# A change to a kernel

A Trainium2 kernel in Tile for eight cores. Each change is traced through the code before it is run; then its result is given, and at the end why.

## The inputs

From the reference program:

~~~python
D_MODEL = 1024
BATCH = 1
SEQ = 256
DEPTH = 2
D_MIX = D_MODEL
D_A = D_MIX // 4
H_A = 4
HD_A = D_A // H_A
CHUNK = 128
D_B = D_MIX // 2
H_B = 4
DH_B = D_B // (2 * H_B)
D_C = D_MIX // 4
G_C = 4
GD_C = D_C // G_C
POOL_WINDOWS = (2, 4, 8, 16)
D_IN = 2 * D_A + 3 * D_B + D_C
Q_BLOCK = 128
NUM_BUCKETS = 32
MAX_EXACT = NUM_BUCKETS // 2
MAX_DISTANCE = 128
D_FF = 2816
N_EXPERTS = 8
TOP_K = 2
D_FF_EXPERT = 3584
N_DENSE = (DEPTH + 1) // 2
N_MOE = DEPTH // 2
ALPHA = (2 * DEPTH) ** 0.25
BETA = (8 * DEPTH) ** -0.25
EPS = 1e-5
kernel_name = "hybrid_gmlp_diffattn_pool_moe_deepnorm"
F32 = jnp.float32
_drawn_inputs = setup_float32
def setup_float32(seed: int = 0) -> dict:
    key = jax.random.key(0)
    ks = jax.random.split(key, 24)
    nrm = lambda k, shape, sc: jax.random.normal(k, shape, F32) * sc
    return {
        "x": nrm(ks[0], (BATCH, SEQ, D_MODEL), 1.0),
        "w_in": nrm(ks[1], (DEPTH, D_MODEL, D_IN), D_MODEL ** -0.5),
        "w_out": nrm(ks[2], (DEPTH, D_MIX, D_MODEL), BETA * D_MIX ** -0.5),
        "gmlp_ws": nrm(ks[3], (DEPTH, H_A, CHUNK, CHUNK), CHUNK ** -0.5),
        "gmlp_bs": 1.0 + nrm(ks[4], (DEPTH, H_A, CHUNK), 0.02),
        "lam_q1": nrm(ks[5], (DEPTH, DH_B), 0.1),
        "lam_k1": nrm(ks[6], (DEPTH, DH_B), 0.1),
        "lam_q2": nrm(ks[7], (DEPTH, DH_B), 0.1),
        "lam_k2": nrm(ks[8], (DEPTH, DH_B), 0.1),
        "diff_subln_g": 1.0 + nrm(ks[9], (DEPTH, 2 * DH_B), 0.02),
        "rel_bias": nrm(ks[10], (NUM_BUCKETS, H_B), 0.5),
        "pool_w": nrm(ks[11], (DEPTH, G_C, GD_C, GD_C), GD_C ** -0.5),
        "pool_scale": 1.0 + nrm(ks[12], (DEPTH, D_C), 0.1),
        "ln1_g": 1.0 + nrm(ks[13], (DEPTH, D_MODEL), 0.02),
        "ln1_b": nrm(ks[14], (DEPTH, D_MODEL), 0.02),
        "ln2_g": 1.0 + nrm(ks[15], (DEPTH, D_MODEL), 0.02),
        "ln2_b": nrm(ks[16], (DEPTH, D_MODEL), 0.02),
        "ffn_w1": nrm(ks[17], (N_DENSE, D_MODEL, D_FF), D_MODEL ** -0.5),
        "ffn_w3": nrm(ks[18], (N_DENSE, D_MODEL, D_FF), D_MODEL ** -0.5),
        "ffn_w2": nrm(ks[19], (N_DENSE, D_FF, D_MODEL), BETA * D_FF ** -0.5),
        "router_w": nrm(ks[20], (N_MOE, D_MODEL, N_EXPERTS), D_MODEL ** -0.5),
        "moe_w1": nrm(ks[21], (N_MOE, N_EXPERTS, D_MODEL, D_FF_EXPERT), D_MODEL ** -0.5),
        "moe_w3": nrm(ks[22], (N_MOE, N_EXPERTS, D_MODEL, D_FF_EXPERT), D_MODEL ** -0.5),
        "moe_w2": nrm(ks[23], (N_MOE, N_EXPERTS, D_FF_EXPERT, D_MODEL), BETA * D_FF_EXPERT ** -0.5),
    }
def setup_float32(seed=0):
    import zlib
    import numpy as np
    out = dict(_drawn_inputs(seed))
    spreads = {}
    factors = {'gmlp_bs': 26.165, 'lam_q1': 2.706, 'diff_subln_g': 7.128, 'pool_scale': 3.912}
    for name, (base, spread) in spreads.items():
        noise = np.random.default_rng([zlib.crc32(name.encode()), seed]).standard_normal(out[name].shape)
        drawn = base * np.exp(spread * noise) if base else spread * noise
        out[name] = __import__('jax').numpy.asarray(drawn.astype(out[name].dtype))
    for name, factor in factors.items():
        out[name] = (out[name] * factor).astype(out[name].dtype)
    return out
def setup_inputs():
    return {k: jnp.asarray(v).astype(jnp.bfloat16) for k, v in setup_float32(0).items()}
~~~

## The kernel

This version passes the check below.

~~~python
import math
import numpy as np
import ml_dtypes
from concourse import mybir, bass
BF = mybir.dt.bfloat16
F32 = mybir.dt.float32
U32 = mybir.dt.uint32
I32 = mybir.dt.int32
ACT = mybir.ActivationFunctionType
ALU = mybir.AluOpType
AX = mybir.AxisListType
ALPHA = 4.0 ** 0.25
EPS = 1e-5
NEG = -1e30
ALL8 = ("core_a", "core_b", "hbm")
HEAD = ("core_a", "core_b")
GROUPS = [list(range(8))]
PUMP = (0, 4, 11, 4, 10, 4, 99)
def input_shard_spec():
    return {
        "gmlp_ws": (None, HEAD, None, None),
        "gmlp_bs": (None, HEAD, None),
        "rel_bias": (None, HEAD),
        "pool_w": (None, HEAD, None, None),
        "pool_scale": (None, HEAD),
        "ffn_w1": (None, None, ALL8),
        "ffn_w3": (None, None, ALL8),
        "ffn_w2": (None, ALL8, None),
        "moe_w1": (None, None, None, ALL8),
        "moe_w3": (None, None, None, ALL8),
        "moe_w2": (None, None, ALL8, None),
    }
def _bucket(d):
    if d < 16:
        return d
    v = 16 + int(math.log(np.float32(d) / 16) / math.log(128 / 16) * 16)
    return min(v, 31)
def _tables():
    cst = np.zeros((128, 7, 128), np.float32)
    cst[:, 0] = np.eye(128)
    cst[:, 1] = np.eye(128)[::-1]
    cst[:, 2] = 1.0 / 1024
    cst[:, 3] = 1.0 / 128
    cst[:, 4] = np.triu(np.ones((128, 128)), 1)
    cst[:, 5] = 1.0
    cst[:8, 6, 0:8] = np.triu(np.ones((8, 8)), 1)
    cst[:8, 6, 8:16] = np.eye(8)
    oh = np.zeros((2, 33, 2, 256), np.float32)
    for c in range(2):
        for j in range(256):
            d = 127 - j
            oh[c, _bucket(d) if d >= 0 else 32, 0, j] = 1
            d = 255 - j
            oh[c, _bucket(d) if c == 1 else 32, 1, j] = 1
    pm = np.zeros((8, 128, 2, 128), np.float32)
    for pid in range(8):
        h, c = divmod(pid, 2)
        w = (2, 4, 8, 16)[h]
        for t in range(128):
            tg = t + 128 * c
            cnt = min(tg + 1, w)
            for sg in range(tg - cnt + 1, tg + 1):
                if sg >= 128 * c:
                    pm[pid, sg - 128 * c, 0, t] += 1.0 / cnt
                else:
                    pm[pid, sg, 1, t] += 1.0 / cnt
            pm[pid, t, 0, t] -= 1.0
    b = ml_dtypes.bfloat16
    return cst.astype(b), oh.astype(b), pm.astype(b)
def kernel(tc, ins, outs):
    nc = tc.nc
    out = outs[0]
    V, S, T, G, Q = nc.vector, nc.scalar, nc.tensor, nc.gpsimd, nc.sync
    cst_np, oh_np, pm_np = _tables()
    cst_d = nc.inline_tensor(cst_np, "cst_tab")
    oh_d = nc.inline_tensor(oh_np, "oh_tab")
    pm_d = nc.inline_tensor(pm_np, "pm_tab")
    pid = nc.partition_id()
    hh = pid // 2
    cc_ = pid % 2
    from contextlib import ExitStack
    st = ExitStack()
    with st:
        wp = st.enter_context(tc.sbuf_pool(name="wp", bufs=1))
        sp = st.enter_context(tc.sbuf_pool(name="sp", bufs=1))
        EW = 7168 + 4096
        mega = wp.tile([128, 8, EW], BF, name="mega")
        def carve(e, lo, n, pat, **kw):
            return mega[:, e, lo:lo + n].rearrange(pat, **kw)
        early = [0]
        def E(shape, dt=BF):
            n = int(np.prod(shape[1:])) * (2 if dt == F32 else 1)
            lo = early[0]
            early[0] = lo + (n + 15) // 16 * 16
            assert early[0] <= EW
            a = mega[0:shape[0], 7, lo:lo + n]
            if dt == F32:
                a = a.bitcast(F32)
            names = "bcdefg"[:len(shape) - 1]
            return a.rearrange(f"p ({' '.join(names)}) -> p {' '.join(names)}", **dict(zip(names, shape[1:]))) if len(shape) > 2 else a
        wi = [carve(5, 0, 4608, "p (k n) -> p k n", k=8), carve(6, 3072, 4608, "p (k n) -> p k n", k=8)]
        f1 = carve(5, 4608, 2816, "p (k n) -> p k n", k=8)
        f3 = carve(5, 7424, 2816, "p (k n) -> p k n", k=8)
        f2 = carve(6, 0, 3072, "p (k n) -> p k n", k=3)
        wo1 = wp.tile([128, 2, 1024], BF, name="wo1")
        wo = [carve(6, 7680, 2048, "p (k n) -> p k n", k=2), wo1[:]]
        cst = wp.tile([128, 7, 128], BF, name="cst")
        S.dma_start(out=cst[:], in_=cst_d[:, :, :])
        ident, anti, o1024, o128, tri, ones, tri8 = (cst[:, i, :] for i in range(7))
        rel = wp.tile([33, 1], BF, name="rel")
        V.memset(rel[32:33, :], NEG)
        S.dma_start(out=rel[0:32, :], in_=ins["rel_bias"][:, :])
        oh = E([33, 512], BF)
        S.dma_start(out=oh[:], in_=oh_d[bass.ds(cc_, 1), :, :, :].rearrange("o p a b -> (o p) (a b)"))
        x_own = E([128, 1024], BF)
        Q.dma_start(out=x_own[:], in_=ins["x"][0, bass.ds(cc_ * 128, 128), :])
        x_oth = E([128, 1024], BF)
        Q.dma_start(out=x_oth[:], in_=ins["x"][0, bass.ds(128 - cc_ * 128, 128), :])
        GRP = ((0, 128, 512), (128, 128, 1024), (512, 64, 256), (448, 64, 0), (256, 128, 1536), (384, 64, 2048))
        def load_wi(l, lo, hi):
            src = ins["w_in"][l, :, :].rearrange("(k p) n -> p k n", p=128)
            return [Q.dma_start(out=wi[l][:, :, off:off + n], in_=src[:, :, bass.ds(hh * n + base, n)]) for off, n, base in GRP[lo:hi]]
        load_wi(0, 0, 4)
        held = load_wi(0, 4, 6)
        lnrow = E([66, 128], BF)
        for i, n in enumerate(("ln1_g", "ln1_b", "ln2_g", "ln2_b")):
            S.dma_start(out=lnrow[16 * i:16 * i + 16, :], in_=ins[n][:, :].rearrange("l (k p) -> (l k) p", p=128))
        S.dma_start(out=lnrow[64:66, :], in_=ins["diff_subln_g"][:, :])
        lamt = E([1, 4, 128], BF)
        for i, n in enumerate(("lam_q1", "lam_k1", "lam_q2", "lam_k2")):
            G.dma_start(out=lamt[:, i, :], in_=ins[n][:, :].rearrange("l d -> (l d)").rearrange("(o n) -> o n", o=1))
        wsn = E([128, 2, 128], BF)
        S.dma_start(out=wsn[:], in_=ins["gmlp_ws"][:, 0, :, :].rearrange("l t s -> t l s"))
        bsr = E([1, 2, 128], BF)
        G.dma_start(out=bsr[:], in_=ins["gmlp_bs"][:, :, :].rearrange("l o t -> o l t"))
        pm = E([128, 2, 128], BF)
        G.dma_start(out=pm[:], in_=pm_d[bass.ds(pid, 1), :, :, :].rearrange("o p a b -> (o p) a b"))
        pw = E([64, 2, 64], BF)
        G.dma_start(out=pw[:], in_=ins["pool_w"][:, 0, :, :].rearrange("l c d -> c l d"))
        psr = wp.tile([128, 2], BF, name="psr")
        G.dma_start(out=psr[64:128, :], in_=ins["pool_scale"][:, :].rearrange("l d -> d l"))
        def load_wo(l):
            w = ins["w_out"][l, :, :]
            held.append(Q.dma_start(out=wo[l][0:64, 0, :], in_=w[bass.ds(hh * 64, 64), :]))
            held.append(Q.dma_start(out=wo[l][64:128, 0, :], in_=w[bass.ds(hh * 64 + 768, 64), :]))
            held.append(Q.dma_start(out=wo[l][:, 1, :], in_=w[bass.ds(hh * 128 + 256, 128), :]))
        x_tok = E([32, 1024], BF)
        for c in range(2):
            held.append(Q.dma_start(out=x_tok[16 * c:16 * c + 16, :], in_=ins["x"][0, bass.ds(pid * 16 + 128 * c, 16), :]))
        load_wo(0)
        held.append(Q.dma_start(out=f1, in_=ins["ffn_w1"][0, :, :].rearrange("(k p) n -> p k n", p=128)))
        held.append(Q.dma_start(out=f3, in_=ins["ffn_w3"][0, :, :].rearrange("(k p) n -> p k n", p=128)))
        held.append(Q.dma_start(out=f2[:, 0:2, :], in_=ins["ffn_w2"][0, 0:256, :].rearrange("(k p) n -> p k n", p=128)))
        held.append(Q.dma_start(out=f2[0:96, 2, :], in_=ins["ffn_w2"][0, 256:352, :]))
        rw = wp.tile([128, 8, 8], BF, name="rw")
        held.append(Q.dma_start(out=rw[:], in_=ins["router_w"][0, :, :].rearrange("(k p) n -> p k n", p=128)))
        dinfo = mybir.DependencyInfo(mybir.DependencyClass.Sync, mybir.DependencyReason.DATA)
        pending = []
        issued = []
        def pump(n, after=None):
            for i in range(min(n, len(pending))):
                d = pending.pop(0)()
                if after is not None and i < 4:
                    tc.add_manual_dep(d.ins, after.ins.name, dinfo, reason="pace")
                if len(issued) >= 4:
                    tc.add_manual_dep(d.ins, issued[-4].ins.name, dinfo, reason="pace")
                issued.append(d)
        def later(out, in_):
            pending.append(lambda: Q.dma_start(out=out, in_=in_))
        def load_moe(e):
            w13 = carve(e, 0, 7168, "p (k j n) -> p k j n", k=8, j=2)
            for j, n in enumerate(("moe_w1", "moe_w3")):
                src = ins[n][0, e, :, :].rearrange("(k p) n -> p k n", p=128)
                for k in range(0, 8, 4):
                    later(w13[:, k:k + 4, j, :], src[:, k:k + 4, :])
            w2 = mega[:, e, 7168:EW].rearrange("p (k n) -> p k n", k=4)
            later(w2[64:128, 0, :], ins["moe_w2"][0, e, 0:64, :])
            src = ins["moe_w2"][0, e, 64:448, :].rearrange("(k p) n -> p k n", p=128)
            later(w2[:, 3, :], src[:, 2, :])
            later(w2[:, 1:3, :], src[:, 0:2, :])
        src = ins["w_in"][1, :, :].rearrange("(k p) n -> p k n", p=128)
        for off, n, base in (GRP[0], GRP[2], GRP[1], GRP[3]) + GRP[4:]:
            later(wi[1][:, :, off:off + n], src[:, :, bass.ds(hh * n + base, n)])
        src = ins["w_out"][1, :, :]
        later(wo[1][0:64, 0, :], src[bass.ds(hh * 64, 64), :])
        later(wo[1][64:128, 0, :], src[bass.ds(hh * 64 + 768, 64), :])
        later(wo[1][:, 1, :], src[bass.ds(hh * 128 + 256, 128), :])
        for e in range(8):
            load_moe(e)
        burst = iter(PUMP)
        pump(next(burst))
        held += issued
        ps1 = ExitStack()
        pp = ps1.enter_context(tc.psum_pool(name="pp", bufs=2))
        def P(shape, dt=F32, tag="a"):
            return pp.tile(shape, dt, name=f"ps_{tag}", tag=tag)
        onesr = E([1, 128], BF)
        V.memset(onesr[:], 1.0)
        onesf = E([1, 128], F32)
        V.memset(onesf[:], 1.0)
        epst = wp.tile([128, 1], F32, name="epst")
        V.memset(epst[:], EPS)
        junk = wp.tile([1, 8], F32, name="junk")
        nosync = mybir.DependencyInfo(mybir.DependencyClass.NoSync, mybir.DependencyReason.DATA)
        ORDER = {mybir.EngineType.PE, mybir.EngineType.Activation, mybir.EngineType.DVE}
        LI = [0.8 - 0.6 * math.exp(-0.3 * l) for l in range(2)]
        def rsqrt(o, i, bias=None, scale=1.0):
            S.activation(o, i, ACT.Ln, bias=epst[0:o.shape[0]] if bias is None else bias, scale=scale)
            S.activation(o, o, ACT.Exp, scale=-0.5)
        def warm(f, x):
            if f == ACT.Ln:
                S.preload_act_table_set("natural_log_exp_and_others")
                return
            S.activation(junk[0:1, 0:1], x, f, bias=epst[0:1], scale=0.0)
        def silu(t, a):
            S.activation(t, a, ACT.Silu)
        lexp = wp.tile([1, 4], F32, name="lexp")
        nlam = wp.tile([128, 2], F32, name="nlam")
        prm = wp.tile([128, 66], F32, name="prm")
        gq = wp.tile([128, 2], F32, name="gq")
        prm4 = prm[:, 0:64].rearrange("p (n l k) -> p n l k", n=4, l=2)
        psc = wp.tile([128, 2], F32, name="psc")
        wsT = E([128, 2, 128], BF)
        resid = sp.tile([128, 8, 2, 16], F32, name="resid0", tag="xf")
        lneg = wp.tile([1, 2], F32, name="lneg")
        bt = E([128, 2, 128])
        bvec = E([1, 512], BF)
        xT = sp.tile([128, 8, 256], BF, name="xT", tag="xT")
        def turn_x(b, xt):
            for half in range(2):
                pt = P([128, 4, 128], BF, "t")
                for k in range(4):
                    T.transpose(pt[:, k, :], xt[:, (half * 4 + k) * 128:(half * 4 + k + 1) * 128], ident)
                (S.copy if b and half else V.tensor_copy)(out=xT[:, half * 4:half * 4 + 4, b * 128:b * 128 + 128], in_=pt[:])
        def bias_table():
            pb = P([1, 512], F32, "a")
            T.matmul(pb[:], lhsT=rel[:], rhs=oh[:], start=True, stop=True)
            V.tensor_copy(out=bvec[:], in_=pb[:])
            for i in range(2):
                row = bvec[0:1, i * 256:i * 256 + 128]
                d = Q.dma_start(out=bt[:, i, :], in_=bass.AP(row.tensor, row.offset, [list(row.ap[0]), [1, 128], [1, 128]]))
            for h in held:
                tc.add_manual_dep(h.ins, d.ins.name, nosync, reason="bias first")
        lsum = wp.tile([1, 4], F32, name="lsum")
        def lam_sums():
            lprod = E([1, 2, 128], F32)
            V.tensor_tensor(lprod[:], lamt[:, 0::2, :], lamt[:, 1::2, :], ALU.mult)
            V.tensor_reduce(out=lsum[:], in_=lprod[:].rearrange("o a (l d) -> o (a l) d", l=2), axis=AX.X, op=ALU.add)
        def lam_final():
            V.tensor_tensor(lneg[:], lexp[:, 2:4], lexp[:, 0:2], ALU.subtract)
            for l in range(2):
                V.tensor_scalar(lneg[:, l:l + 1], lneg[:, l:l + 1], -LI[l], None, ALU.add)
            plam = P([128, 2], F32, "b")
            T.matmul(plam[:], lhsT=onesf[:], rhs=lneg[:], start=True, stop=True)
            V.tensor_copy(out=nlam[:], in_=plam[:])
        def params():
            pln = P([128, 66], BF, "b")
            T.transpose(pln[:], lnrow[:], ident[0:66, 0:66])
            pws = P([128, 2, 128], BF, "b")
            for l in range(2):
                T.transpose(pws[:, l, :], wsn[:, l, :], ident)
            V.tensor_copy(out=wsT[:], in_=pws[:])
            for l in range(2):
                G.affine_select(out=wsT[:, l, :], in_=wsT[:, l, :], pattern=[[1, 128]], compare_op=ALU.is_ge, fill=0.0, base=0, channel_multiplier=-1)
            V.tensor_copy(out=prm[:], in_=pln[:])
            for l in range(2):
                V.tensor_scalar(gq[:, l:l + 1], prm[:, 64 + l:65 + l], 1.0 - LI[l], None, ALU.mult)
            V.tensor_copy(out=psc[64:128, :], in_=psr[64:128, :])
        zero = carve(5, 10240, 512, "p (o n) -> p (o n)", o=1)
        V.memset(zero, 0.0)
        def busy(n, x=None):
            pj = P([128, 512], F32, "p")
            for _ in range(n):
                if x is None:
                    T.matmul(pj[:], lhsT=ident, rhs=cst[:, 0:4, :].rearrange("p a b -> p (a b)"), start=True, stop=True)
                else:
                    T.matmul(pj[:], lhsT=x[:, 0:128], rhs=x, start=True, stop=True)
        def turn_tok():
            ptc = P([128, 8, 2, 16], BF, "t")
            for k in range(8):
                T.transpose(ptc[:, k, :, :].rearrange("p c t -> p (c t)"), x_tok[:, k * 128:k * 128 + 128], ident[0:32, 0:32])
            S.copy(out=resid[:], in_=ptc[:])
        def allgather(src, dst, pat):
            n = src.shape[-1] // 2
            with tc.collective(replica_groups=GROUPS, shared_outs=[dst], sems=1) as cc:
                inc = 0
                for i in range(2):
                    inc += cc.remote_dma_broadcast_einops(dst[:, :, i * n:i * n + n], src[:, i * n:i * n + n], remote_sem=cc.sems[0], repeat=pat)
                cc.wait_inc(cc.sems[0], inc, acquire=[dst])
        def alltoall(src, dst, pat, parts=1):
            n = src.shape[-1] // parts
            with tc.collective(replica_groups=GROUPS, shared_outs=[dst], sems=1) as cc:
                inc = 0
                for i in range(parts):
                    inc += cc.remote_dma_broadcast_einops(dst[:, :, i * n:i * n + n], src[:, :, i * n:i * n + n], remote_sem=cc.sems[0], rearrange=pat)
                cc.wait_inc(cc.sems[0], inc, acquire=[dst])
        qz = []
        for l in range(2):
            z = E([128, 2, 128])
            G.memset(z[:], 0.0)
            qz.append(z)
        early[0] += 512
        mark = early[0]
        def mix(l, xT):
            w = wi[l]
            def projT(off, n, ntok, tag):
                p = P([n, ntok], F32, tag)
                for k in range(8):
                    T.matmul(p[:], lhsT=w[:, k, off:off + n], rhs=xT[:, k, 0:ntok], start=(k == 0), stop=(k == 7))
                return p
            qT = qz[l]
            kT = E([128, 256], BF)
            uT = E([64, 128], F32)
            va = E([128, 64], F32)
            if l == 0:
                warm(ACT.Gelu, epst[0:1])
                busy(5, zero)
                turn_x(0, x_own)
                bias_table()
                busy(2, zero)
            pq = projT(0, 128, 128, "a")
            V.tensor_scalar(qT[0:64, 0, :], pq[0:64, :], 0.125, None, ALU.mult)
            S.activation(qT[64:128, 1, :], pq[64:128, :], ACT.Copy, scale=0.125)
            if l == 0:
                turn_x(1, x_oth)
            def keys():
                pk = projT(128, 128, 256, "a")
                V.tensor_copy(out=kT[:], in_=pk[:])
            if l == 0:
                lam_sums()
                keys()
            pva = P([128, 64], F32, "b")
            for k in range(8):
                T.matmul(pva[:], lhsT=xT[:, k, 0:128], rhs=w[:, k, 512:576], start=(k == 0), stop=(k == 7))
            S.activation(va[:], pva[:], ACT.Gelu)
            pu = projT(448, 64, 128, "b")
            S.activation(uT[:], pu[:], ACT.Gelu)
            warm(ACT.Ln, uT[0:1, 0:1])
            pl = [P([128, 256], F32, "ap"[m]) for m in range(2)]
            bts = bt[:].rearrange("p a b -> p (a b)")
            for m in (1, 0):
                T.matmul(pl[m][:], lhsT=anti, rhs=bts, start=True, stop=False)
            if l:
                keys()
            for m in (1, 0):
                T.matmul(pl[m][:], lhsT=qT[:, m, :], rhs=kT[:], start=False, stop=True)
            mx = [E([128, 1], F32) for m in range(2)]
            pe = [E([128, 256], BF) for m in range(2)]
            sm = [E([128, 1], F32) for m in range(2)]
            bst = E([128, 6], F32)
            mv = E([128, 2], F32)
            if l == 0:
                S.activation(lexp[:], lsum[:], ACT.Exp)
            for m in (1, 0):
                V.tensor_reduce(out=mx[m][:], in_=pl[m][:], axis=AX.X, op=ALU.max, negate=True)
                S.activation(pe[m][:], pl[m][:], ACT.Exp, bias=mx[m][:], accum_out=sm[m][:])
            if l == 0:
                lam_final()
            V.bn_stats(bst[:], va[:])
            V.bn_aggr(mv[:], bst[:])
            rc = [E([128, 1], F32) for m in range(4)]
            V.reciprocal(rc[0][:], sm[1][:])
            vv = E([128, 2, 192], BF)
            pv = [P([128, 192], F32, "p") for b in range(2)]
            for b in range(2):
                for k in range(8):
                    T.matmul(pv[b][:], lhsT=xT[:, k, b * 128:b * 128 + 128], rhs=w[:, k, 256:448], start=(k == 0), stop=(k == 7))
                S.copy(out=vv[:, b, :], in_=pv[b][:])
            V.scalar_tensor_tensor(rc[1][:], sm[0][:], nlam[:, l:l + 1], rc[0][:], ALU.mult, ALU.mult)
            at = E([128, 256], BF)
            V.scalar_tensor_tensor(at[:], pe[1][:], rc[1][:], pe[0][:], ALU.mult, ALU.add)
            V.scalar_tensor_tensor(rc[2][:], sm[0][:], EPS, sm[0][:], ALU.mult, ALU.mult)
            pat_ = P([128, 2, 128], BF, "t")
            for b in range(2):
                T.transpose(pat_[:, b, :], at[:, b * 128:b * 128 + 128], ident)
            aT = E([128, 2, 128], BF)
            V.tensor_copy(out=aT[:], in_=pat_[:])
            if l == 0:
                params()
            rsqrt(mv[:, 1:2], mv[:, 1:2])
            po = P([128, 128], F32, "a")
            for b in range(2):
                T.matmul(po[:], lhsT=aT[:, b, :], rhs=vv[:, b, 0:128], start=(b == 0), stop=(b == 1))
            pc = P([64, 128], F32, "b")
            for b in range(2):
                T.matmul(pc[:], lhsT=vv[:, b, 128:192], rhs=pm[:, b, :], start=(b == 0), stop=(b == 1))
            yT = [E([128, 128], BF) for i in range(2)]
            sq = E([128, 128], BF)
            S.activation(sq[:], po[:], ACT.Square, accum_out=rc[3][:])
            rsqrt(rc[3][:], rc[3][:], rc[2][:], 1.0 / 128)
            vn = E([128, 64], BF)
            V.tensor_scalar(vn[:], va[:], mv[:, 0:1], mv[:, 1:2], ALU.subtract, ALU.mult)
            yc = E([64, 128], BF)
            V.tensor_copy(out=yc[:], in_=pc[:])
            psg = P([64, 128], F32, "p")
            T.matmul(psg[:], lhsT=onesr[:, 0:64], rhs=bsr[:, l, :], start=True, stop=False)
            T.matmul(psg[:], lhsT=vn[:], rhs=wsT[:, l, :], start=False, stop=True)
            pc2 = P([128, 128], F32, "b")
            T.matmul(pc2[64:128, :], lhsT=pw[:, l, :], rhs=yc[:], start=True, stop=True)
            S.activation(yT[0][64:128, :], pc2[64:128, :], ACT.Copy, scale=psc[64:128, l:l + 1])
            V.tensor_tensor(yT[0][0:64, :], uT[:], psg[:], ALU.mult)
            on = E([128, 128], BF)
            V.tensor_scalar(on[:], po[:], rc[3][:], None, ALU.mult)
            pon = P([128, 128], BF, "t")
            T.transpose(pon[:], on[:], ident)
            V.tensor_scalar(yT[1][:], pon[:], gq[:, l:l + 1], None, ALU.mult)
            if l == 0:
                turn_tok()
            fo = sp.tile([128, 8, 8, 16], BF, name=f"fm{l}", tag="fo")
            ph = [P([128, 4, 8, 16], F32, "ab"[half]) for half in range(2)]
            for i in range(2):
                for half in range(2):
                    for kk in range(4):
                        k = half * 4 + kk
                        T.matmul(ph[half][:, kk, :, :].rearrange("p s t -> p (s t)"), lhsT=wo[l][:, i, k * 128:k * 128 + 128], rhs=yT[i][:], start=(i == 0 and kk == 0), stop=(i == 1), skip_group_check=True)
                    if i:
                        last = (S.copy if half else V.tensor_copy)(out=fo[:, :, half * 4:half * 4 + 4, :], in_=ph[half][:].rearrange("p k s t -> p s k t"))
            busy(5)
            pump(next(burst), last)
            return fo
        def mixer(l, xT, res):
            early[0] = mark
            with tc.manual_schedule(engines=ORDER):
                fo = mix(l, xT)
            rc = sp.tile([128, 8, 8, 16], BF, name=f"rm{l}", tag="rc")
            alltoall(fo[:].rearrange("p s k t -> p s (k t)"), rc[:].rearrange("p r k t -> p r (k t)"), "R p S t -> S p R t")
            pr = P([128, 2, 8, 16], F32, "b")
            for h in range(4):
                T.matmul(pr[:].rearrange("p c k t -> p (c k t)"), lhsT=ident, rhs=rc[:, 2 * h:2 * h + 2, :, :].rearrange("p c k t -> p (c k t)"), start=(h == 0), stop=(h == 3))
            return lnorm(pr[:].rearrange("p c k t -> p k c t"), res, 0, l)
        def lnorm(h, res, which, l):
            with tc.manual_schedule(engines=ORDER):
                return lnorm_(h, res, which, l)
        def lnorm_(h, res, which, l):
            early[0] = mark
            r = E([128, 8, 2, 16], F32)
            for c in range(2):
                V.scalar_tensor_tensor(r[:, :, c, :], res[:, :, c, :], ALPHA, h[:, :, c, :], ALU.mult, ALU.add)
            r3 = r[:].rearrange("p k c t -> p k (c t)")
            rb = E([128, 8, 32])
            S.copy(out=rb[:], in_=r3)
            sq = E([128, 8, 32])
            V.tensor_tensor(sq[:], r3, r3, ALU.mult)
            pst = [P([128, 32], F32, "ab"[j]) for j in range(2)]
            for p, x in zip(pst, (rb, sq)):
                for k in range(8):
                    T.matmul(p[:], lhsT=o1024, rhs=x[:, k, :], start=(k == 0), stop=(k == 7))
            if (which, l) != (2, 1):
                busy(20 if l == 0 else 17)
            m2 = sp.tile([128, 32], F32, name="m2", tag="m2")
            rstd = sp.tile([128, 32], F32, name="rstd", tag="rstd")
            mean = sp.tile([128, 32], F32, name="mean", tag="mean")
            V.tensor_copy(out=mean[:], in_=pst[0][:])
            V.scalar_tensor_tensor(m2[:], pst[0][:], -1.0, mean[:], ALU.mult, ALU.mult)
            V.tensor_tensor(rstd[:], pst[1][:], m2[:], ALU.add)
            V.tensor_scalar(rstd[:], rstd[:], 0.0, None, ALU.max)
            rsqrt(rstd[:], rstd[:])
            if (which, l) != (2, 1):
                warm({(0, 0): ACT.Silu, (2, 0): ACT.Gelu, (0, 1): ACT.Ln}[which, l], rstd[0:1, 0:1])
            t = E([128, 8, 32], F32)
            g = prm4[:, which, l, :].rearrange("p (k o) -> p k o", o=1).to_broadcast([128, 8, 32])
            b = prm4[:, which + 1, l, :].rearrange("p (k o) -> p k o", o=1).to_broadcast([128, 8, 32])
            V.tensor_tensor(t[:], r3, mean[:].rearrange("p (o n) -> p o n", o=1).to_broadcast([128, 8, 32]), ALU.subtract)
            V.tensor_tensor(t[:], t[:], g, ALU.mult)
            for i in (0, 4):
                V.tensor_tensor(t[:, i:i + 4, :], t[:, i:i + 4, :], rstd[:].rearrange("p (o n) -> p o n", o=1).to_broadcast([128, 4, 32]), ALU.mult)
            xn = sp.tile([128, 8, 32], BF, name="xn", tag="xn")
            for i in (0, 4):
                last = V.tensor_tensor(xn[:, i:i + 4, :], t[:, i:i + 4, :], b[:, i:i + 4, :], ALU.add)
            xf = sp.tile([128, 8, 2, 16], F32, name="xf", tag="xf")
            G.tensor_tensor(xf[:].rearrange("p k c t -> p k (c t)"), t[:], b, ALU.add)
            if (which, l) != (2, 1):
                pump(next(burst), last)
            return xn, xf
        def gather(xn, n):
            xA = sp.tile([128, 8, 8, 32], BF, name="xA" + n, tag="xA")
            allgather(xn[:].rearrange("p k t -> p (k t)"), xA[:].rearrange("p r k t -> p r (k t)"), "R p f -> S p R f")
            return xA
        def reduce_partials(fo):
            rc = sp.tile([128, 8, 256], BF, name="fr", tag="rc")
            alltoall(fo[:].rearrange("p s k t -> p s (k t)"), rc[:], "R p S t -> S p R t", 2)
            pr = P([128, 8, 2, 16], F32, "a")
            for k in range(8):
                T.matmul(pr[:].rearrange("p k c t -> p (k c t)"), lhsT=ident, rhs=rc[:, k, :], start=(k == 0), stop=(k == 7))
            return pr
        xn, res = mixer(0, xT, resid)
        x1 = gather(xn, "a")
        hT = sp.tile([128, 3, 256], BF, name="hT", tag="hT")
        with tc.manual_schedule(engines=ORDER):
            for f in range(3):
                n = 128 if f < 2 else 96
                pab = P([128, 2, 256], F32, "a")
                for j, w in enumerate((f1, f3)):
                    for k in range(8):
                        T.matmul(pab[0:n, j, :], lhsT=w[:, k, f * 128:f * 128 + n], rhs=x1[:, :, k, :], start=(k == 0), stop=(k == 7))
                th = sp.tile([128, 256], F32, name="th", tag="th")
                silu(th[0:n], pab[0:n, 0, :])
                V.tensor_tensor(hT[0:n, f, :], th[0:n], pab[0:n, 1, :], ALU.mult)
            warm(ACT.Ln, th[0:1, 0:1])
            fo = sp.tile([128, 8, 8, 32], BF, name="fo", tag="fo")
            pf = [P([128, 2, 8, 32], F32, "bp"[j2 // 2]) for j2 in range(4)]
            for fs in ((0, 1), (2,)):
                for j2 in range(4):
                    for jj in range(2):
                        j = j2 * 2 + jj
                        for f in fs:
                            n = 128 if f < 2 else 96
                            T.matmul(pf[j2][:, jj, :, :].rearrange("p s t -> p (s t)"), lhsT=f2[0:n, f, j * 128:j * 128 + 128], rhs=hT[0:n, f, :], start=(f == jj == 0), stop=(f == 2 and jj == 1), skip_group_check=True)
                    if 2 in fs:
                        last = (V.tensor_copy if j2 % 2 else S.copy)(out=fo[:, :, j2 * 2:j2 * 2 + 2, :], in_=pf[j2][:].rearrange("p k s t -> p s k t"))
        busy(6, hT[:, 0:2, :].rearrange("p f n -> p (f n)"))
        pump(next(burst), last)
        pr = reduce_partials(fo)
        xn, res = lnorm(pr[:], res, 2, 0)
        x2 = gather(xn, "b")
        xT1 = sp.tile([128, 8, 256], BF, name="xT1", tag="xT")
        x25 = x2[:].rearrange("p r k (c t) -> p k r c t", c=2)
        V.tensor_copy(out=xT1[:, :, 0:128].rearrange("p k (r t) -> p k r t", r=8), in_=x25[:, :, :, bass.ds(cc_, 1), :].rearrange("p k r o t -> p k r (o t)"))
        S.copy(out=xT1[:, :, 128:256].rearrange("p k (r t) -> p k r t", r=8), in_=x25[:, :, :, bass.ds(1 - cc_, 1), :].rearrange("p k r o t -> p k r (o t)"))
        xn, res = mixer(1, xT1, res)
        xg = gather(xn, "c")
        for e in range(8):
            G.memset(mega[0:64, e, 7168:8192], 0.0)
        x3t = sp.tile([128, 8, 256], BF, name="x3", tag="xT")
        def x3(k, b):
            return x3t[:, k, b * 128:b * 128 + 128]
        io256 = wp.tile([128, 256], BF, name="io256")
        G.iota(io256[:], pattern=[[1, 256]], base=0, channel_multiplier=0, allow_small_or_imprecise_dtypes=True)
        i8 = io256[:, 0:8].rearrange("p (o n) -> p o n", o=1).to_broadcast([128, 2, 8])
        def oh_of(e):
            if e > 3:
                oh = mega[:, 1, 3072 + 512 * e:3584 + 512 * e].rearrange("p (b s) -> p b s", b=2)
            else:
                oh = sp.tile([128, 2, 256], BF, name="ohe", tag="ohe", bufs=2)
            for b in range(2):
                (G if e > 1 else V).tensor_scalar(oh[:, b, :], io256[:], pos[:, b, e:e + 1], None, ALU.is_equal)
            return oh
        with tc.manual_schedule(engines=ORDER):
            for b in range(2):
                for copy, lo, hi in ((V.tensor_copy, 0, 4), (S.copy, 4, 6), (G.tensor_copy, 6, 8)):
                    copy(out=x3t[:, lo:hi, b * 128:b * 128 + 128].rearrange("p k (r t) -> p k r t", r=4), in_=xg[:, 4 * b:4 * b + 4, lo:hi, :].rearrange("p r k t -> p k r t"))
            plg = [P([128, 8], F32, "ab"[b]) for b in range(2)]
            xn3 = sp.tile([128, 2, 8, 128], BF, name="xn3", tag="rc")
            m8 = sp.tile([128, 2, 8], F32, name="m8")
            ix = sp.tile([128, 2, 8], U32, name="ix")
            def turns(b):
                for half in range(2):
                    pt = P([128, 4, 128], BF, "tp"[half])
                    for k in range(4):
                        T.transpose(pt[:, k, :], x3(half * 4 + k, b), ident)
                    S.copy(out=xn3[:, b, half * 4:half * 4 + 4, :], in_=pt[:])
            for b in range(2):
                for k in range(8):
                    T.matmul(plg[b][:], lhsT=x3(k, b), rhs=rw[:, k, :], start=(k == 0), stop=(k == 7))
                V.max(m8[:, b, :], plg[b][:])
                V.max_index(ix[:, b, :], m8[:, b, :], plg[b][:])
                if b == 0:
                    turns(0)
            turns(1)
            busy(1)
            ixf = sp.tile([128, 2, 2], F32, name="ixf")
            V.tensor_copy(out=ixf[:], in_=ix[:, :, 0:2])
            e12 = sp.tile([128, 2, 2, 8], F32, name="e12")
            for j in range(2):
                V.tensor_tensor(e12[:, j, :, :], i8, ixf[:, :, j:j + 1].to_broadcast([128, 2, 8]), ALU.is_equal)
            sel = sp.tile([128, 2, 8], BF, name="sel")
            V.tensor_tensor(sel[:], e12[:, 0, :, :], e12[:, 1, :, :], ALU.add)
            dd = sp.tile([128, 2, 1], F32, name="dd")
            pct = P([8, 1], F32, "b")
            for b in range(2):
                T.matmul(pct[:], lhsT=sel[:, b, :], rhs=ones[:, 0:1], start=(b == 0), stop=(b == 1))
            ppos = P([128, 2, 8], F32, "a")
            T.matmul(ppos[:, 0, :], lhsT=tri, rhs=sel[:, 0, :], start=True, stop=True)
            T.matmul(ppos[:, 1, :], lhsT=ones, rhs=sel[:, 0, :], start=True, stop=False)
            T.matmul(ppos[:, 1, :], lhsT=tri, rhs=sel[:, 1, :], start=False, stop=True)
            pos = sp.tile([128, 2, 8], F32, name="pos")
            V.tensor_scalar(pos[:], sel[:], -1000.0, 1000.0, ALU.mult, ALU.add)
            V.tensor_tensor(dd[:], m8[:, :, 1:2], m8[:, :, 0:1], ALU.subtract)
            ctr = sp.tile([8, 128], BF, name="ctr")
            V.tensor_copy(out=ctr[:], in_=pct[:].to_broadcast([8, 128]))
            pO = P([128, 16], F32, "b")
            T.matmul(pO[:], lhsT=ctr[:], rhs=tri8[0:8, 0:16], start=True, stop=True)
            V.tensor_tensor(pos[:], pos[:], ppos[:], ALU.add)
            ebi = sp.tile([1, 16], I32, name="ebi")
            V.tensor_scalar(ebi[:, 8:16], pO[0:1, 8:16], 1.0, None, ALU.max)
            V.tensor_copy(out=ebi[:, 0:8], in_=pO[0:1, 0:8])
            off = sp.tile([128, 8], F32, name="off")
            V.tensor_copy(out=off[:], in_=pO[:, 0:8])
            oh = oh_of(0)
            S.activation(dd[:], dd[:], ACT.Exp)
            warm(ACT.Silu, dd[0:1, 0:1, 0])
            gg = sp.tile([128, 2, 2], F32, name="gg")
            G.tensor_scalar(gg[:, :, 0:1], dd[:], 1.0, None, ALU.add)
            V.reciprocal(gg[:, :, 0:1], gg[:, :, 0:1])
            G.tensor_tensor(gg[:, :, 1:2], dd[:], gg[:, :, 0:1], ALU.mult)
            val = sp.tile([128, 2, 8], F32, name="val")
            G.tensor_tensor(val[:], pos[:], off[:].rearrange("p (o n) -> p o n", o=1).to_broadcast([128, 2, 8]), ALU.add)
            idx = sp.tile([128, 2, 2], F32, name="idx")
            for j in range(2):
                G.tensor_tensor(e12[:, j, :, :], e12[:, j, :, :], val[:], ALU.mult)
        V.tensor_reduce(out=idx[:], in_=e12[:], axis=AX.X, op=ALU.add)
        idq = sp.tile([128, 4, 4], F32, name="idq")
        for q in range(4):
            G.tensor_scalar(idq[:, q, :], idx[:].rearrange("p j b -> p (j b)"), -128.0 * q, None, ALU.add)
        ps1.close()
        yT = mega[:, 0, 0:6144].rearrange("p (d s) -> p d s", d=8)
        ohg = mega[:, 0, 6144:7168].rearrange("p (b s) -> p b s", b=2)
        o2 = mega[:, 0, 7168:8192].rearrange("p (b s) -> p b s", b=2)
        gtb = mega[:, 1, 0:1024].rearrange("p (q t) -> p q t", q=4)
        yN = mega[:, 1, 1024:5120].rearrange("p (i n) -> p i n", i=4)
        t3 = wo1[:, 0, :].rearrange("p (f n) -> p f n", f=4)
        xgb = [sp.tile([128, 8, 256], BF, name=f"xg{i}", tag=t) for i, t in enumerate(("xT", "xA"))]
        hb = sp.tile([128, 2, 4, 256], BF, name="hb", tag="fo")
        G.memset(hb[0:64, :, 0, :], 0.0)
        th = sp.tile([128, 4, 256], BF, name="th2", tag="hT")
        G.memset(th[:], 0.0)
        with tc.psum_pool(name="pb", bufs=1) as pbp:
            B = [pbp.tile([128, 2, 256], F32, name=f"bank{i}") for i in range(8)]
            def half_t(i):
                return B[i][:].rearrange("p a b -> p (a b)").bitcast(BF).rearrange("p (d n) -> p d n", d=8)
            def fetch(e, oh):
                xg = xgb[e % 2]
                for q in range(4):
                    pt = B[3 + q % 2]
                    for kk in range(2):
                        for b in range(2):
                            T.matmul(pt[:, kk, :].shape_from_register(sPE[e]), lhsT=xn3[:, b, 2 * q + kk, :], rhs=oh[:, b, :].shape_from_register(sPE[e]), start=(b == 0), stop=(b == 1))
                    if q % 2:
                        S.activation(xg[:, 2 * q:2 * q + 2, :].shape_from_register(sA[e][0]), pt[:].shape_from_register(sA[e][0]), ACT.Copy)
                    else:
                        V.tensor_copy(out=xg[:, 2 * q:2 * q + 2, :].shape_from_register(sV[e][0]), in_=pt[:].shape_from_register(sV[e][0]))
                    yield
            nu = [0]
            def up(e):
                x = xgb[e % 2]
                for g in range(4):
                    pa = B[nu[0] % 3]
                    nu[0] += 1
                    cs = (2 * g, 2 * g + 1)[:2 if g < 3 else 1]
                    for c in cs:
                        for k in range(8):
                            lo = k * 896 + c * 128
                            T.matmul(pa[:, c % 2, :].shape_from_register(sPE[e]), lhsT=mega[:, e, lo:lo + 128], rhs=x[:, k, :].shape_from_register(sPE[e]), start=(k == 0), stop=(k == 7))
                    for c in cs:
                        for half in range(2 if c < 3 else (1 if c == 3 else 0)):
                            S.activation(th[64 - 64 * half:128 - 64 * half, c + half, :].shape_from_register(sA[e][1]), pa[64 * half:64 * half + 64, c % 2, :].shape_from_register(sA[e][1]), ACT.Silu)
                        lo = 64 if c == 3 else 0
                        if c >= 3:
                            S.activation(t3[lo:128, c - 3, :].shape_from_register(sA[e][1]), pa[lo:128, c % 2, :].shape_from_register(sA[e][1]), ACT.Copy)
                            V.tensor_tensor(hb[lo:128, e % 2, c - 3, :], th[lo:128, c - 3, :], t3[lo:128, c - 3, :], ALU.mult)
                    yield
            def down(e):
                for q in range(4):
                    py = B[5 + q % 2]
                    for i in range(2):
                        for f in range(4):
                            lo = 7168 + f * 1024 + (2 * q + i) * 128
                            T.matmul(py[:, i, :].shape_from_register(sPE[e]), lhsT=mega[:, e, lo:lo + 128], rhs=hb[:, e % 2, f, :].shape_from_register(sPE[e]), start=(f == 0), stop=(f == 3))
                    (S.copy if q % 2 else V.tensor_copy)(out=yT[:, 2 * q:2 * q + 2, bass.ds(ofs[e], 256)], in_=py[:])
                    yield
            acc = [B[i] for i in (3, 4, 0, 2)]
            def turn(q, banks):
                y = yN[:, q, :]
                for h, bank in enumerate(banks):
                    pt = half_t(bank)
                    for d in range(4):
                        T.transpose(pt[:, d, :], yT[:, 4 * h + d, q * 128:q * 128 + 128], ident)
                    (V.tensor_copy if h else S.copy)(out=y[:, 512 * h:512 * h + 512], in_=pt[:, 0:4, :].rearrange("p d n -> p (d n)"))
            def combine(qs):
                for i in range(4):
                    for q in qs:
                        for j in (2 * i, 2 * i + 1):
                            T.matmul(acc[i][:, j % 2, :], lhsT=yN[:, q, j * 128:j * 128 + 128], rhs=gtb[:, q, :], start=(q == 0 and j % 2 == 0), stop=(q == 3 and j % 2 == 1), skip_group_check=True)
            with tc.manual_schedule(engines=ORDER | {mybir.EngineType.Pool}):
                for b in B[5:8]:
                    T.matmul(b[:].rearrange("p a b -> p (a b)"), lhsT=ident, rhs=xn3[:, 0, 0:4, :].rearrange("p k n -> p (k n)"), start=True, stop=True)
                PEe, ACe, DVe = mybir.EngineType.PE, mybir.EngineType.Activation, mybir.EngineType.DVE
                why = "counts of 256 tokens and their exclusive sums"
                _, cnt = nc.values_load_multi_w_load_instructions(ebi[:, 8:16], engines=[PEe, ACe, DVe], min_val=1, max_val=256, skip_runtime_bounds_check_because=why)
                _, ofs = nc.values_load_multi_w_load_instructions(ebi[:, 0:8], engines=[ACe, DVe], min_val=0, max_val=512, skip_runtime_bounds_check_because=why)
                def shapes(eng, lists):
                    regs = [eng.shape_register(i) for i in range(len(lists))]
                    for i in range(0, len(lists), 4):
                        eng.move_shape(regs[i:i + 4], lists[i:i + 4])
                    return regs
                sPE = shapes(T, [[(1, cnt[e])] for e in range(8)])
                KIND = ([(1, None), (256, 2)], [(1, None)])
                sV_, sA_ = (shapes(eng, [[(a, cnt[e] if b is None else b) for a, b in kind] for kind in KIND for e in range(8)]) for eng in (V, S))
                sV, sA = ([[r[8 * i + e] for i in range(2)] for e in range(8)] for r in (sV_, sA_))
                ohs = [oh, oh_of(1)]
                for _ in fetch(0, oh):
                    pass
                gates = []
                for e in range(8):
                    part = {"U": up(e)}
                    if e < 7:
                        part["F"] = fetch(e + 1, ohs[e + 1])
                    if e < 6:
                        ohs.append(oh_of(e + 2))
                    if e > 0:
                        part["D"] = down(e - 1)
                    for i, p in enumerate("UFFUFUFU" if e == 0 else "UFFUFDUFDUDD" if e < 7 else "UDDUDDU"):
                        next(part[p])
                    for _ in range(2):
                        if gates:
                            gates.pop(0)()
                    if e == 1:
                        def gate(eng, b, q):
                            eng.tensor_scalar(ohg[:, b, q * 128:q * 128 + 128], io256[:, 0:128], idq[:, q, b:b + 1], gg[:, b, 0:1], ALU.is_equal, ALU.mult)
                            eng.tensor_scalar(o2[:, b, q * 128:q * 128 + 128], io256[:, 0:128], idq[:, q, 2 + b:3 + b], gg[:, b, 1:2], ALU.is_equal, ALU.mult)
                        def gate_sum(eng, b):
                            eng.tensor_tensor(ohg[:, b, :], ohg[:, b, :], o2[:, b, :], ALU.add)
                        gates += [lambda b=b, q=q: gate(G, b, q) for b in range(2) for q in range(4)] + [lambda b=b: gate_sum(G, b) for b in range(2)]
                pt = half_t(7)
                for q in range(4):
                    for b in range(2):
                        T.transpose(pt[:, 2 * q + b, :], ohg[:, b, q * 128:q * 128 + 128], ident)
                V.tensor_copy(out=gtb.rearrange("p q t -> p (q t)"), in_=pt[:].rearrange("p d n -> p (d n)"))
                turn(0, (5, 6))
                next(part["U"])
                turn(1, (7, 2))
                combine((0,))
                for _ in down(7):
                    pass
                combine((1,))
                turn(2, (7, 1))
                turn(3, (5, 6))
                combine((2, 3))
                fo = sp.tile([128, 8, 8, 32], BF, name="fo2", tag="fo")
                for j in range(4):
                    (V.tensor_copy if j % 2 else S.copy)(out=fo[:, :, j * 2:j * 2 + 2, :], in_=acc[j][:].rearrange("p k (s t) -> p s k t", s=8))
                warm(ACT.Ln, None)
        ps2 = ExitStack()
        pp = ps2.enter_context(tc.psum_pool(name="pp2", bufs=2))
        busy(6)
        pr = reduce_partials(fo)
        xn, _ = lnorm(pr[:], res, 2, 1)
        xo = sp.tile([32, 1024], BF, name="xo", tag="rc")
        for half in range(2):
            pt = P([32, 4, 128], BF, "t")
            for k in range(4):
                T.transpose(pt[:, k, :], xn[:, half * 4 + k, :], ident)
            (V.tensor_copy if half else S.copy)(out=xo[:, 512 * half:512 * half + 512], in_=pt[:].rearrange("p k n -> p (k n)"))
        oA = mega[0:32, 0, 0:8192].rearrange("p (r n) -> p r n", r=8)
        allgather(xo[:], oA, "R p f -> S p R f")
        for c in range(2):
            Q.dma_start(out=out[0, c * 128:c * 128 + 128, :].rearrange("(r t) n -> t r n", r=8), in_=oA[16 * c:16 * c + 16, :, :])
        ps2.close()
~~~

## The check

Each version is built for the chip and then run in the instruction-level simulator with its race detector on. The run must end, and the outputs must be finite and agree with the reference within bounds. A version can fail by a data race, a semaphore race, a deadlock, NaN or inf, wrong values, a read of memory that it has not written, or a refusal by the build. The simulator fills memory that was never written with NaN and refuses most reads of bytes that still belong to an earlier tile. Tile gives a tile its slot at its first write; tiles of one tag take their slots in the order in which the code first writes them, while other ready work may be reordered; a deadlock over slots is found when the kernel is built.

## Change 1, to the kernel above

~~~diff
--- before.py
+++ after.py
@@ -677,19 +677,22 @@
                 PEe, ACe, DVe = mybir.EngineType.PE, mybir.EngineType.Activation, mybir.EngineType.DVE
                 why = "counts of 256 tokens and their exclusive sums"
                 _, cnt = nc.values_load_multi_w_load_instructions(ebi[:, 8:16], engines=[PEe, ACe, DVe], min_val=1, max_val=256, skip_runtime_bounds_check_because=why)
-                _, ofs = nc.values_load_multi_w_load_instructions(ebi[:, 0:8], engines=[ACe, DVe], min_val=0, max_val=512, skip_runtime_bounds_check_because=why)
-                def shapes(eng, lists):
-                    regs = [eng.shape_register(i) for i in range(len(lists))]
+                def shapes(eng, lists, at=0):
+                    regs = [eng.shape_register(at + i) for i in range(len(lists))]
                     for i in range(0, len(lists), 4):
                         eng.move_shape(regs[i:i + 4], lists[i:i + 4])
                     return regs
                 sPE = shapes(T, [[(1, cnt[e])] for e in range(8)])
                 KIND = ([(1, None), (256, 2)], [(1, None)])
-                sV_, sA_ = (shapes(eng, [[(a, cnt[e] if b is None else b) for a, b in kind] for kind in KIND for e in range(8)]) for eng in (V, S))
-                sV, sA = ([[r[8 * i + e] for i in range(2)] for e in range(8)] for r in (sV_, sA_))
-                ohs = [oh, oh_of(1)]
+                def walks(eng, i, es):
+                    return shapes(eng, [[(a, cnt[e] if b is None else b) for a, b in KIND[i]] for e in es], 8 * i + es[0])
+                sV = [[r] for r in walks(V, 0, range(4))]
+                sA = [list(r) for r in zip(walks(S, 0, range(8)), walks(S, 1, range(8)))]
                 for _ in fetch(0, oh):
                     pass
+                ohs = [oh, oh_of(1)]
+                sV += [[r] for r in walks(V, 0, range(4, 8))]
+                _, ofs = nc.values_load_multi_w_load_instructions(ebi[:, 0:8], engines=[ACe, DVe], min_val=0, max_val=512, skip_runtime_bounds_check_because=why)
                 gates = []
                 for e in range(8):
                     part = {"U": up(e)}
~~~

### Trace

1. The diff, in order.
   - The `ofs` load of `ebi[:, 0:8]` on ACT and DVE moves from before the shape tables to after `fetch(0, oh)`.
   - `shapes` gains `at`, the first register index.
   - `sV_`/`sA_` are replaced by `walks(eng, i, es)`. DVE gets kind 0 only, for experts 0–3 first; ACT still gets both kinds.
   - `ohs = [oh, oh_of(1)]` moves after `fetch(0, oh)`. It touches tag `ohe` (2 slots).
   - `sV += ...range(4, 8)` is added after that.
   - No PSUM bank, tile shape or tag is added.

2. Register indices by hand. Before, the list order was kind, then expert, so kind i of expert e sat at `8 * i + e`. Now `8 * i + es[0]` is passed as `at`:
   - `walks(V, 0, range(4))` takes 0–3.
   - `walks(V, 0, range(4, 8))` takes 4–7.
   - `walks(S, 0, range(8))` takes 0–7.
   - `walks(S, 1, range(8))` takes 8–15.

   Inside `shapes` the list index starts at 0 while the register is `at + i`, so `regs[0:4]` of the last call is 8–11, paired with experts 0–3 of kind 1, and `regs[4:8]` is 12–15 with experts 4–7. Every `move_shape` still gets four registers starting at a multiple of four. No two calls on one engine overlap. `shapes(T, ...)` keeps `at=0`.

3. Does any reader need the dropped DVE kind 1? Uses of `sV`: only `fetch`, with `sV[e][0]`. In `up`, the DVE product `V.tensor_tensor(hb[lo:128, e % 2, c - 3, :], ...)` takes plain slices, and the shaped work there, PE's matmuls with `sPE[e]` aside, is on ACT with `sA[e][1]`. In `down`, the copies are plain 256-wide. `zip` yields `[kind0, kind1]` per expert, so `sA[e][0]` has `[(1, cnt), (256, 2)]` for the two-slab copy and `sA[e][1]` has `[(1, cnt)]`. Nothing indexes `sV[e][1]`.

4. Are names bound when used? `fetch(0, oh)` runs with `sPE[0]`, `sV[0]` and `sA[0]`, all set; `oh` comes from the earlier schedule block. `fetch(1, ohs[1])` is created in trip e=0, when `ohs` has two entries and `sV` has eight, and runs its first step there after `U`. The middle trip e=3 uses `sV[4][0]`, appended by then; the last fetch, in e=6, uses `sV[7][0]`. `ofs` is first read by `down(0)` in trip e=1. `sV +=` is in the body of `kernel` itself, so the closure sees the extended list.

5. Can the DVE register moves for experts 4–7 disturb a copy still in flight? The pending DVE copies of `fetch(0)` use register 0; the moves write 4–7. Disjoint. `cnt[4..7]` must stay alive on DVE across `fetch(0)`. No printed line rewrites them: the `ofs` load yields its own values and is traced after the last `cnt` use on that engine.

6. Does the later `ofs` load still see its bytes? `ebi[:, 0:8]` is written by `V.tensor_copy(out=ebi[:, 0:8], in_=pO[0:1, 0:8])`. `ebi` has its own name in `sp`, and no other tile takes that tag, so its bytes persist until this read. Both consumers, the ACT and DVE copies in `down`, use those engines' values. The write is a tracked tile access, so ACT's wait on DVE is generated at the new place too.

7. Order under the manual schedule and possible deadlock. DVE now runs: `fetch(0)` copies q=0 and q=2, `oh_of(1)`, moves, `ofs` load. PE runs the three bank-initialising matmuls, then `fetch(0)` into B[3], B[4], B[3], B[4]. q=2 waits for DVE's q=0 copy; q=3 for ACT's q=1 copy. None of these needs `oh_of(1)`. PE then runs `up(0)`, needing all of xg0, and afterwards `fetch(1)`, needing `oh_of(1)`, which DVE reaches after its q=2 copy without waiting on anything from `up(0)`. ACT runs the q=1 and q=3 copies, its load, then the Silu work. The graph has no back edge.

8. Slots of `ohe`: expert 0 first writes slot one in the previous block, expert 1 takes slot two, now later but still before `oh_of(2)`, which is traced in trip e=0 on Pool. Expert 2 needs slot one, released by `fetch(0)`'s matmuls, already ahead on PE. First-write order 0, 1, 2, 3 is kept. `oh_of(1)` reads `pos` and `io256`, both complete and not overwritten later.

9. Weighing: contents and indices match for every used register, and each moved read keeps its writer. The riskiest new access is the DVE use of registers 4–7, first by `fetch(4)` in trip e=3; it is closed by `sV += [[r] for r in walks(V, 0, range(4, 8))]` standing before the loop on the same engine. A pass is the forecast.

Verdict before the run: it passes the check (chance of passing: 93 in 100).

### Result

The version passed the check.

## Why change 1 passed

A near version read memory that it had not written, or went out of bounds:

~~~text
concourse.bass_interp.WorkerFailure: Worker process crashed during simulation: 1 (exit code 1), 2 (exit code 1), 3 (exit code 1), 4 (exit code 1), 5 (exit code 1), 6 (exit code 1), 7 (exit code 1), 8 (exit code 1)
Worker 1 raised RuntimeError: Attempt to read data for sbuf tensor xg0_1050 (id: 70) accessed memory that's potentially conflicting with
- x3_938 (line 524, id: 52)
(The other workers' errors are in this exception's `raised`, and on stderr.)
~~~

From that version to this one:

~~~diff
--- before.py
+++ after.py
@@ -678,6 +678,6 @@
                 why = "counts of 256 tokens and their exclusive sums"
                 _, cnt = nc.values_load_multi_w_load_instructions(ebi[:, 8:16], engines=[PEe, ACe, DVe], min_val=1, max_val=256, skip_runtime_bounds_check_because=why)
-                def shapes(eng, lists):
-                    regs = [eng.shape_register(i) for i in range(len(lists))]
+                def shapes(eng, lists, at=0):
+                    regs = [eng.shape_register(at + i) for i in range(len(lists))]
                     for i in range(0, len(lists), 4):
                         eng.move_shape(regs[i:i + 4], lists[i:i + 4])
@@ -686,5 +686,5 @@
                 KIND = ([(1, None), (256, 2)], [(1, None)])
                 def walks(eng, i, es):
-                    return shapes(eng, [[(a, cnt[e] if b is None else b) for a, b in KIND[i]] for e in es])
+                    return shapes(eng, [[(a, cnt[e] if b is None else b) for a, b in KIND[i]] for e in es], 8 * i + es[0])
                 sV = [[r] for r in walks(V, 0, range(4))]
                 sA = [list(r) for r in zip(walks(S, 0, range(8)), walks(S, 1, range(8)))]
~~~

The rule comes from the code: a shape register on one engine holds the last walk moved into it, so walks that must live together need different indices. The place most easily broken is ACT, where `walks(S, 0, range(8))` and `walks(S, 1, range(8))` must both survive into the expert loop. `8 * i + es[0]` passed as `at` puts them at 0–7 and 8–15; DVE's two calls take 0–3 and 4–7.

The near version lacks `at`, so both ACT calls take 0–7 and the second replaces `[(1, cnt), (256, 2)]` with `[(1, cnt)]`. In `fetch(0)` the ACT copies for q=1 and q=3 then fill one slab of two, leaving slabs 3 and 7 of the first `xg` buffer unwritten. That buffer has tag `xT`, formerly `x3t`'s, so the `up(0)` matmul reading `x[:, 3, :]` likely meets x3's bytes; the message names xg0 and x3 but no instruction.

DVE's second call would also have replaced experts 0–3's registers with the counts of 4–7, after `fetch(0)`; what that alone does was not run. In the kernel before the change, one list per engine gave every walk its own index.

On a chip. No chip run of this version is shown, and a pass in the simulator leaves that open.

The trace in hindsight. The forecast was right. Step 2 decided it: the four calls take 0–3, 4–7, 0–7 and 8–15, which recounts correctly, and it checks that no two calls on one engine overlap. Step 3 closes the dropped DVE kind 1, since only `sV[e][0]` is read. Steps 4 to 8 recount as well: `fetch(4)` in trip e=3, three initialising matmuls, banks B[3] and B[4] alternating, `ohe` written in order 0, 1, 2, 3. The result settles the doubts on the moved `ofs` load and the later `oh_of(1)`: neither deadlocks nor races in the simulator. One sentence of step 7 is loose: PE does not finish `up(0)` before `fetch(1)`, since "UFFUFUFU" interleaves their steps after the first step of `up(0)`; its finding of no deadlock does not depend on this.

To carry over. When one call that fills a table of shape registers is split into several, list the register indices each call takes per engine and check that no later call lands on a walk still to be used.
